# A change to a kernel

A Trainium2 kernel in raw Bass. Each change is traced through the code before it is run; then its result is given, and at the end why.

## The inputs

From the reference program:

~~~python
D_MODEL = 1024
BATCH = 1
SEQ = 2048
DEPTH = 1
CHUNK = 64
EPS = 1e-6
NEG = -1e30
A_HEADS = 8
A_KV_HEADS = 2
A_HEAD_DIM = 64
A_WINDOW = 128
A_WIN_CHUNKS = A_WINDOW // CHUNK
B_HEADS = 8
B_HEAD_DIM = 64
B_KV_RANK = 128
IDX_HEADS = 8
IDX_DIM = 64
TOPK_MAX = 256
Q_BLOCK = 128
REL_BUCKETS = 32
REL_MAX_DIST = 128
N_BIAS_HEADS = A_HEADS + B_HEADS
D_FF = ((-(-8 * D_MODEL // 3)) + 255) // 256 * 256
A_Q_W = A_HEADS * A_HEAD_DIM
A_KV_W = A_KV_HEADS * A_HEAD_DIM
B_Q_W = B_HEADS * B_HEAD_DIM
IDX_Q_W = IDX_HEADS * IDX_DIM
SPLITS = [A_Q_W, A_KV_W, A_KV_W, B_Q_W, B_KV_RANK, IDX_Q_W, IDX_DIM, IDX_HEADS, D_MODEL, D_MODEL]
D_IN = sum(SPLITS)
kernel_name = "hybrid_swa_sink_dsa_gated_trunk"
_drawn_inputs = setup_inputs
def setup_inputs(seed: int = 0) -> dict:
    key = jax.random.key(seed)
    ks = jax.random.split(key, 20)
    f32 = jnp.float32
    def nrm(k, shape, scale):
        return jax.random.normal(k, shape, f32) * scale
    def gain(k, shape):
        return 1.0 + 0.02 * jax.random.normal(k, shape, f32)
    return {
        "x": jax.random.normal(ks[0], (BATCH, SEQ, D_MODEL), f32),
        "norm1_g": gain(ks[1], (DEPTH, D_MODEL)),
        "w_in": nrm(ks[2], (DEPTH, D_MODEL, D_IN), D_MODEL ** -0.5),
        "rel_bias": nrm(ks[3], (REL_BUCKETS, N_BIAS_HEADS), 0.5),
        "sinks": nrm(ks[4], (DEPTH, A_HEADS), 0.5),
        "kv_norm_g": gain(ks[5], (DEPTH, B_KV_RANK)),
        "w_uk": nrm(ks[6], (DEPTH, B_KV_RANK, B_HEAD_DIM), B_KV_RANK ** -0.5),
        "w_uv": nrm(ks[7], (DEPTH, B_KV_RANK, B_HEAD_DIM), B_KV_RANK ** -0.5),
        "w_branch_a": nrm(ks[8], (DEPTH, A_Q_W, D_MODEL), A_Q_W ** -0.5),
        "w_branch_b": nrm(ks[9], (DEPTH, B_Q_W, D_MODEL), B_Q_W ** -0.5),
        "w_out": nrm(ks[10], (DEPTH, D_MODEL, D_MODEL), D_MODEL ** -0.5),
        "norm2_g": gain(ks[11], (DEPTH, D_MODEL)),
        "w_ffn_gate": nrm(ks[12], (DEPTH, D_MODEL, D_FF), D_MODEL ** -0.5),
        "w_ffn_up": nrm(ks[13], (DEPTH, D_MODEL, D_FF), D_MODEL ** -0.5),
        "w_ffn_down": nrm(ks[14], (DEPTH, D_FF, D_MODEL), D_FF ** -0.5),
        "norm_f_g": gain(ks[15], (D_MODEL,)),
    }
def setup_inputs(seed=0):
    import zlib
    import numpy as np
    out = dict(_drawn_inputs(seed))
    spreads = {}
    factors = {'norm1_g': 5.125, 'sinks': 8.0, 'kv_norm_g': 8.0, 'norm2_g': 3.851, 'norm_f_g': 2.862}
    for name, (base, spread) in spreads.items():
        noise = np.random.default_rng([zlib.crc32(name.encode()), seed]).standard_normal(out[name].shape)
        drawn = base * np.exp(spread * noise) if base else spread * noise
        out[name] = __import__('jax').numpy.asarray(drawn.astype(out[name].dtype))
    for name, factor in factors.items():
        out[name] = (out[name] * factor).astype(out[name].dtype)
    return out
~~~

## The kernel

This version passes the check below. Parts that the changes do not touch are left out, as marked.

~~~python
import numpy as np
import concourse.bass as bass
from concourse import mybir
from contextlib import ExitStack
P = 128
ROWS = 512
JT = ROWS // P
HEADS, HD = 8, 64
KVH = 2
NEG = -1e30
EPS = 1e-6
LOWEST = -3e38
SLOTS = 8
# ... lines 14 to 20 left out
    def made(self, sem, key, by=1):
        self.now[sem.name] = self.now.get(sem.name, 0) + by
        self.seen[(sem.name, key)] = self.now[sem.name]
        return by
    def n(self, sem, key):
        return self.known.get((sem.name, key), 1)
def trunk_program(nc, io, known):
# ... lines 28 to 30 left out
    SEQ, D = x.shape[1], x.shape[2]
    DFF = io["w_ffn_gate"].shape[2]
    NB = SEQ // ROWS
    KT = D // P
    ET = HEADS * HD // P
    FT = DFF // P
    TOPK = min(256, SEQ // 4)
    TK = TOPK // P
    PARTS = [range(a, min(a + SLOTS, FT)) for a in range(0, FT, SLOTS)]
    C = Count(known)
    n, made = C.n, C.made
    w_in = io["w_in"][0]
    COL = dict(aq=0, ak=512, av=640, bq=768, lat=1280, iq=1408, ikw=1920, gate=1992)
    with ExitStack() as ctx:
# ... lines 45 to 68 left out
        SS, SQA, SQB, SQC = (new(s, [P, JT], f32) for s in ("SS", "SQA", "SQB", "SQC"))
# ... lines 70 to 106 left out
        KBhi, KBlo = at("KBhi", [P, SEQ], f32r, rX), at("KBlo", [P, SEQ], f32r, rX + 8192)
        VB = at("VB", [P, SEQ // P, P], f32r, rX + 16384)
        AKhi, AKlo = (at(s, [P, KVH, (JT + 1) * P], f32r, rX + 24576 + 5120 * i) for i, s in enumerate(("AKhi", "AKlo")))
        VA = at("VA", [P, JT + 1, KVH, P], f32r, rX + 34816)
        QH = dict(a=at("QA", [P, HEADS, ROWS], f32r, rQ), b=at("QB", [P, HEADS, ROWS], f32r, rM))
# ... lines 112 to 135 left out
        GL = at("GL", [P, 2, 2, ROWS], f32, rM)
        M1 = at("M1", [P, 2, ROWS], f32, rM + 8192)
        MGhi, MGlo = at("MGhi", [P, KT, ROWS], f32r, r3), at("MGlo", [P, KT, ROWS], f32r, r3 + 16384)
        FFhi, FFlo = at("FFhi", [P, SLOTS, ROWS], f32r, r3), at("FFlo", [P, SLOTS, ROWS], f32r, r3 + 16384)
# ... lines 140 to 144 left out
        ftab_ready, ftab_out, tab_in, taba_ready = (sem(s) for s in ("ftab_ready", "ftab_out", "tab_in", "taba_ready"))
# ... lines 146 to 152 left out
        var_ready, std_ready, rinv_ready = sem("var_ready"), sem("std_ready"), sem("rinv_ready")
# ... lines 154 to 161 left out
        a_in, b_in, sc_in = sem("a_in"), sem("b_in"), sem("sc_in")
        relu_ready, score_added, score_ready = sem("relu_ready"), sem("score_added"), sem("score_ready")
        topk_step, dropped, mask_ready = sem("topk_step"), sem("dropped"), sem("mask_ready")
        threshold_set, tiles_counted = sem("threshold_set"), sem("tiles_counted")
        found_ready, tile_signed, big_set, root_loaded = sem("found_ready"), sem("tile_signed"), sem("big_set"), sem("root_loaded")
        gate_ready = sem("gate_ready")
        gate_out = [sem(f"gate_out{i}") for i in range(2)]
        gate_in = [[sem(f"gate_in{i}{s}") for s in "ab"] for i in range(2)]
        masked, negmax, probs, values_done = sem("masked"), sem("negmax"), sem("probs"), sem("values_done")
# ... lines 171 to 175 left out
        gated, merged, m_hi, m_split = sem("gated"), sem("merged"), sem("m_hi"), sem("m_split")
        silu_ready, ff_ready, ff_hi, ff_split = (sem(s) for s in ("silu_ready", "ff_ready", "ff_hi", "ff_split"))
# ... lines 178 to 183 left out
        def bank(key):
# ... lines 185 to 199 left out
        def weights(w, rows, c0, width=P):
            return w[rows[0] * P:(rows[-1] + 1) * P, c0:c0 + width].rearrange("(k p) c -> p k c", p=P)
        def proj_jobs(b, kind, tiles, width=P):
# ... lines 203 to 235 left out
        def units(b, kind):
            return [(b, kind, j, h) for j in range(JT) for h in range(0, HEADS, 4 if kind == "a" else 1)]
# ... lines 238 to 242 left out
        def chunks_of(u):
            b, kind, j, _ = u
            return [(0, LGW)] if kind == "a" else chunks(key_tiles(b, kind, j)[0] * P)
# ... lines 246 to 264 left out
        def probabilities(b, kind, p, h, t):
            i, _, e = pair_heads(b, kind, p)[h]
# ... lines 267 to 277 left out
        def score_times(b):
            times = [first_at(b, "a", p) - 9 for p in range(PAIRS)]
            masks, ring, k = mask_times(b)[PAIRS:], 2 if b else 4, 0
            for p in range(PAIRS):
                for _, u, _ in pair_heads(b, "b", p):
                    for c, w in chunks_of(u):
                        count = len(halves(c, w))
                        for a in range(count):
                            late, soon = masks[k] - (3 if p else 2) - (count - 1 - a), masks[k] - 1
                            times.append(late if k < ring else min(max(late, masks[k - ring]), soon))
                        k += 1
            return rising(times)
# ... lines 290 to 297 left out
        def due(times, i):
            return sum(t == i for t in times)
        FIRST = -9
# ... lines 301 to 324 left out
        first_count = [0]
# ... lines 326 to 334 stand in the diff
            def load_x(b):
# ... lines 336 to 351 left out
            def spill(key):
                kind, b, m = key
                rows = slice(b * ROWS, (b + 1) * ROWS)
                if kind == "iq" and m == 0 and b + 1 < NB:
                    sp.wait_ge(bank_full, n(bank_full, ("xt", b, KT - 1)))
# ... lines 357 to 359 left out
                if kind == "ak":
                    sp.wait_ge(k_ready, n(k_ready, (b, "ak", 2 * KVH - 1)))
                    for i, src in enumerate((AKShi, AKSlo)):
                        made(ak_out, (b, i), 16)
                        sp.dma_start(io["akd"][i, :, :, rows], src[:, :, :].bitcast(f32)).then_inc(ak_out, 16)
# ... lines 365 to 369 left out
                if kind == "bq" and m == 1:
                    sp.wait_ge(k_ready, n(k_ready, (b, "kb", 0)))
                    for i, src in enumerate((KBShi, KBSlo)):
                        made(kb_out, (b, i), 16)
                        sp.dma_start(io["kbd"][i, :, rows], src[:, :].bitcast(f32)).then_inc(kb_out, 16)
                    sp.wait_ge(v_ready, n(v_ready, (b, "vb", 0)))
                    made(vb_out, b, 16)
                    sp.dma_start(io["vbd"][:, b * JT:(b + 1) * JT, :], VBS[:, :, :].bitcast(f32)).then_inc(vb_out, 16)
                if kind == "gate" and m == 2 * KT - 1 and 0 < b < NB - 1:
                    for j in searched(b):
                        spill_scores(b, j)
            def spill_scores(b, j):
                w = width_of(b, j)
# ... lines 383 to 410 stand in the diff
                sp.dma_start(SCD[:, j, 0:w], io["scd"][b, j, :, 0:w]).then_inc(sc_in, 16)
            def load_tables():
                for r in range(2):
                    sp.wait_ge(q_out[r], n(q_out[r], QUERIES[-2 + r]))
                sp.wait_ge(ak_out, n(ak_out, (NB - 1, 1)))
                sp.wait_ge(ftab_out, 256)
                for s, tab in enumerate((TABA, TABB)):
                    skew = bass.AP(io["ft"].tensor, s * HEADS * P * FTW + P - 1, [[FTW - 1, P], [P * FTW, HEADS], [1, BAND]])
                    sp.dma_start(tab[:, :, :], skew).then_inc(tab_in, 16)
            def first_attention(t):
                if t == 22:
                    load_tables()
                if t == 23:
# ... lines 424 to 439 stand in the diff
                if t == 31:
# ... lines 441 to 447 stand in the diff
                k, width = src.shape[1], src.shape[2]
# ... lines 449 to 452 left out
                first_attention(i - PROJ + len(projections(NB - 1)))
# ... lines 454 to 460 left out
                b = key[2] if key[0] == "fd" else key[1]
                LAST = PARTS[-1][0]
                if b + 1 < NB:
# ... lines 464 to 479 stand in the diff
                    sp.dma_start(GFB[:, :], io["norm_f_g"].partition_broadcast(P)).then_inc(gf_in, 16)
                if key == ("fd", LAST, b, 1, len(PARTS[-1]) // 2 - 1):
# ... lines 482 to 484 left out
            for j in range(JT):
                sp.wait_ge(out_done[j], 16 * NB)
        @block.gpsimd
        def _(pool):
            def attend(b, first_job):
                def add_sink(i):
                    u = units(b, "a")[i]
                    h0 = u[3]
                    pool.wait_ge(masked, n(masked, (u, 0)))
                    nc.gpsimd.tensor_tensor(SN[:, i % 4, :], SINK[:, h0:h0 + 4], MX[:, i % 4, :], ALU.subtract
                                            ).then_inc(sink_ready, made(sink_ready, u))
                def whole_sums(kind, q):
                    j, hs = q // 2, slice(4 * (q % 2), 4 * (q % 2) + 4)
                    if kind == "b" and len(chunks_of(units(b, "b")[4 * q])) == 1:
                        return
                    last = (b, "a", 2 * q + 1) if kind == "a" else (units(b, "b")[4 * q + 3], 1)
                    pool.wait_ge(probs, n(probs, last))
                    nc.gpsimd.tensor_tensor(RS[:, j, hs], RS[:, j, hs], ES[:, j, hs], ALU.add
                                            ).then_inc(sums_whole, made(sums_whole, (b, kind, q)))
                if b == 0:
                    pool.wait_ge(ident_in, 16)
                    nc.gpsimd.tensor_tensor(FOLD[:, :], IDENT[:, 0:HD], IDENT[:, HD:P], ALU.add).then_inc(fold_set, 1)
                for i in range(FIRST, len(all_groups(b)) + AFTER):
                    for kind, q in QUADS:
                        if i == quad_end(b, kind, q):
                            whole_sums(kind, q)
                    for u in range(PAIRS // 2):
                        if i == first_at(b, "a", 2 * u + 1) - 6:
                            add_sink(u)
                    if i == first_at(b, "b", 0):
                        split(first_job)
                        split(first_job + 1)
# ... lines 517 to 533 left out
        def _(pe):
# ... lines 535 to 544 left out
            def drained(kind):
                for sem_, key in releases[kind][-len(rings[kind]):]:
                    pe.wait_ge(sem_, n(sem_, key))
# ... lines 548 to 551 left out
            def job(mhi, mlo, release, ready=None, todo=None, owed=0, beside=None):
# ... lines 553 to 558 left out
                for s in range(k):
                    if ready is not None:
                        pe.wait_ge(ready[0], n(ready[0], (*ready[1], s)))
# ... lines 562 to 568 left out
            def branch(b, m, s, beside=None):
# ... lines 570 to 572 left out
                for c in range(2):
# ... lines 574 to 577 left out
                    for e in range(ET):
                        if m + c == 0:
                            pe.wait_ge(os_ready, n(os_ready, (b, s, e)))
                        if beside is not None:
                            beside(c * ET + e)
# ... lines 583 to 589 stand in the diff
                        i = job_no[0]
                        job_no[0] += 1
                        hi, lo = (w[i % 2][:, :, :].rearrange("p (k s) c -> p k (s c)", k=2) for w in (WHI, WLO))
                        pe.wait_ge(w_split, i + 1)
                        for j in range(JT):
                            r = slice(j * P, (j + 1) * P)
                            for kk in range(2):
                                s = 2 * q + kk
                                if half == 0 and j == 0:
                                    pe.wait_ge(ready, n(ready, (b, part[s])))
                                last = three(dst[j][:, :], shi[:, s, r], slo[:, s, r], hi[:, kk, :], lo[:, kk, :],
# ... lines 601 to 606 stand in the diff
                    yield
                    pe.wait_ge(ready, n(ready, (*key[1:], k)))
# ... lines 609 to 611 left out
                yield
# ... lines 613 to 630 left out
            def project(b):
# ... lines 632 to 654 left out
                for s, (kind, m) in enumerate(SECOND):
# ... lines 656 to 663 left out
                    if s == 0:
                        drained("low")
# ... lines 666 to 680 left out
                    if s == KVSLOT:
# ... lines 682 to 686 left out
                        dst = take("bank", v_ready, (b, "vb", 0), ("vb", b))
                        for j in range(JT):
                            last = three(dst[:, j * HD:(j + 1) * HD], LThi[:, j * P:(j + 1) * P], LTlo[:, j * P:(j + 1) * P],
                                         WUVhi[:, :], WUVlo[:, :], True, True)
# ... lines 691 to 698 stand in the diff
                        v, s0, g = tiles * P, (first - b * JT + 1) * P, h0 // (HEADS // KVH)
                        dst = take("logits", masked, (u, 0))
                        for i in range(4):
                            d, q = dst[:, i * BAND:i * BAND + v], QH["a"][:, h0 + i, j * P:(j + 1) * P]
                            nc.tensor.matmul(d, q, AKhi[:, g, s0:s0 + v], start=True, stop=False)
                            last = nc.tensor.matmul(d, q, AKlo[:, g, s0:s0 + v], start=False, stop=True)
                            if i == 3:
# ... lines 706 to 712 stand in the diff
                    for u in units(b, "b"):
                        _, _, j, h0 = u
                        tiles = key_tiles(b, "b", j)[0]
                        q = QH["b"][:, h0, j * P:(j + 1) * P]
                        for c, w in chunks_of(u):
                            dst = take("logits", masked, (u, c)) if b else take("low", masked, (u, c), ("lg", u))
# ... lines 719 to 765 left out
                def out_transposes(kind, j):
# ... lines 767 to 770 left out
                        last = nc.tensor.transpose(dst[:, e, :], ON[j % 2][:, 2 * e:2 * e + 2, :].rearrange("p h d -> p (h d)"),
                                                   IDENT[:, :])
# ... lines 773 to 780 stand in the diff
                        next(scores)
                    if i >= 0:
                        values(*seq[i])
# ... lines 784 to 788 left out
                drained("logits")
# ... lines 790 to 795 left out
                drained("values")
# ... lines 797 to 806 stand in the diff
                            branch(b, m, s)
                rows(("wo",), b, MGhi, MGlo, range(KT), m_split)
                def turn(tiles):
                    dst = [take("low", h_split, (b, 1, k), ("x2t", b, k)) for k in tiles]
# ... lines 811 to 821 left out
                for part in PARTS:
                    for i in part:
                        if i == 0:
                            job(H2hi, H2lo, (silu_ready, (b, i)), ready=(h_split, (b, 1)), beside=turn_more)
# ... lines 826 to 832 stand in the diff
            def full(key):
                act.wait_ge(bank_full, n(bank_full, key))
                return bank(key)
            def root(which):
                act.wait_ge(var_ready, n(var_ready, which))
                nc.scalar.activation(RV[:, :], RV[:, :], ACT.Sqrt).then_inc(std_ready, made(std_ready, which))
# ... lines 839 to 868 left out
            def root_rows(b):
                act.wait_ge(var_ready, n(var_ready, (b, 0)))
                nc.scalar.activation(SS[:, :], SS[:, :], ACT.Sqrt).then_inc(std_ready, made(std_ready, (b, 0)))
# ... lines 872 to 874 left out
            for s in range(2):
                bk = full(("ft", s))
# ... lines 877 to 883 stand in the diff
                        _, _, j, h0 = u
# ... lines 885 to 895 left out
                    for p in range(PAIRS):
# ... lines 897 to 899 left out
                        for s in range(len(chunks_of(heads[0][1]))):
                            for i, u, _ in heads:
                                _, _, j, h0 = u
# ... lines 903 to 908 left out
                def x_copy(kind, q):
                    act.wait_ge(values_done, n(values_done, last_group(b, kind, 2 * q + 1)))
                    if QUADS.index((kind, q)) >= 2:
                        act.wait_ge(trans_full, n(trans_full, ("x", b) + QUADS[QUADS.index((kind, q)) - 2]))
# ... lines 913 to 919 left out
                seq = all_groups(b)
# ... lines 921 to 926 stand in the diff
                        act.wait_ge(trans_full, n(trans_full, key))
                        if i >= 3:
                            act.wait_ge(values_done, n(values_done, (b,) + seq[i - 3]))
# ... lines 930 to 934 left out
                    for _ in range(due(exp_times(b), i)):
                        next(probabilities_)
                    for kind, q in QUADS:
# ... lines 938 to 948 stand in the diff
                for _, j, h, c, w in score_units(b):
                    key = (b, j, h, c)
# ... lines 951 to 988 left out
            def project(b):
                rows = slice(b * ROWS, (b + 1) * ROWS)
# ... lines 991 to 1056 left out
            for b in range(NB):
                project(b)
            for _ in early:
                pass
            for b in range(NB):
# ... lines 1062 to 1082 stand in the diff
                for m in range(KT):
# ... lines 1084 to 1091 stand in the diff
                    act.dma_start(X1[:, j, :], x[0, b * ROWS + j * P:b * ROWS + (j + 1) * P, :]).then_inc(xr_in[j], 16)
                def square(stage, half, j):
                    act.wait_ge(rows_added, n(rows_added, (b, stage, half, j)))
                    if last_square[0] is not None:
# ... lines 1096 to 1100 left out
                def root_row(stage, which, j):
                    act.wait_ge(rows_squared, n(rows_squared, (b, stage, 1, j)))
                    nc.scalar.activation(SS[:, j:j + 1], SQB[:, j:j + 1], ACT.Sqrt, bias=SQC[:, j:j + 1], scale=1.0 / D
                                         ).then_inc(std_ready, made(std_ready, (b, which, j)))
# ... lines 1105 to 1111 stand in the diff
                    nc.scalar.activation(XH[:, j, :], X1[:, j, :], ACT.Copy, scale=SS[:, j:j + 1]
                                         ).then_inc(rows_normed[1], made(rows_normed[1], (b, j)))
                last_square = [None]
                look("wo")
# ... lines 1116 to 1128 left out
                for part in PARTS:
                    for i in part:
                        bk = full(("fg", b, i))
                        if i >= 2:
                            act.wait_ge(ff_ready, n(ff_ready, (b, i - 2)))
# ... lines 1134 to 1153 stand in the diff
            def full(key):
                dve.wait_ge(bank_full, n(bank_full, key))
                return bank(key)
            def reciprocal_std(which, key, width):
                dve.wait_ge(logits_full, n(logits_full, key))
                bk = logits(key)[:, 0:ROWS]
                nc.vector.tensor_scalar(RV[:, :], bk, 1.0 / width, EPS, ALU.mult, ALU.add
                                        ).then_inc(var_ready, made(var_ready, which))
                dve.wait_ge(std_ready, n(std_ready, which))
                nc.vector.reciprocal(RV[:, :], RV[:, :]).then_inc(rinv_ready, made(rinv_ready, which))
                dve.wait_ge(rinv_ready, n(rinv_ready, which))
            def scaled_rows(b):
# ... lines 1166 to 1169 left out
                dve.wait_ge(std_ready, n(std_ready, (b, 0)))
                nc.vector.reciprocal(SS[:, :], SS[:, :]).then_inc(rinv_ready, made(rinv_ready, (b, 0)))
                dve.wait_ge(rinv_ready, n(rinv_ready, (b, 0)))
# ... lines 1173 to 1270 left out
            def attend(b):
                def masks():
                    for p in range(PAIRS):
                        i, u, e0 = pair_heads(b, "a", p)[0]
                        _, _, j, h0 = u
# ... lines 1276 to 1292 left out
                    for p in range(PAIRS):
# ... lines 1294 to 1301 left out
                        for i, u, _ in pair_heads(b, "b", p):
                            j, slot = u[2], i % LGRING[b]
                            for s, (c, cw) in enumerate(chunks_of(u)):
# ... lines 1305 to 1307 left out
                                nc.vector.tensor_tensor_reduce(
                                    LGB[b][slot][:, c:c + cw], scores_bank(u, c)[:, 0:cw], mask_of(b)[:, j, c:c + cw], 1.0,
                                    MXB[:, slot, 0:1] if s else LOWEST, ALU.subtract, ALU.max, MXB[:, slot, s:s + 1]
                                    ).then_inc(masked, made(masked, (u, c)))
                                if s + 1 == len(chunks_of(u)):
                                    dve.wait_ge(masked, n(masked, (u, c)))
# ... lines 1314 to 1327 left out
                def invert(kind, q):
# ... lines 1329 to 1331 left out
                    nc.vector.reciprocal(RS[:, j, hs], RS[:, j, hs]).then_inc(inverted, made(inverted, (b, kind, q)))
# ... lines 1333 to 1336 left out
                seq = all_groups(b)
# ... lines 1338 to 1343 stand in the diff
                        dve.wait_ge(pt_hi, n(pt_hi, key))
                        nc.vector.tensor_tensor(PTlo[r][:, 0:w, :], trans(key)[:, 0:w, :], PThi[r][:, 0:w, :].bitcast(f32),
                                                ALU.subtract).then_inc(pt_ready, made(pt_ready, key))
                        next(ending[0], None)
                    for _ in range(due(mask_times(b), i)):
# ... lines 1349 to 1384 left out
            def project(b):
# ... lines 1386 to 1393 left out
                rows = slice(b * ROWS, (b + 1) * ROWS)
# ... lines 1395 to 1407 left out
                for s, (kind, m) in enumerate(SECOND):
# ... lines 1409 to 1453 left out
                    if b + 1 == NB and s == len(SECOND) - 2:
                        dve.wait_ge(tab_in, 32)
                        for h in range(HEADS):
                            nc.vector.tensor_tensor(TABA[:, h, :], TABA[:, h, :], BANDM[:, :], ALU.add).then_inc(taba_ready, 1)
# ... lines 1458 to 1464 left out
            for b in range(NB):
                project(b)
            for _ in early:
                pass
# ... lines 1469 to 1479 stand in the diff
                    dve.wait_ge(bank_full, n(bank_full, ("br", b, m, s)))
                    bk = branch_bank(b, m, s)
                    if s == 0:
                        if m >= 2:
                            dve.wait_ge(merged, n(merged, (b, m - 2)))
                        nc.vector.tensor_tensor(M1[:, m % 2, :], bk[:, :], GL[:, m % 2, s, :], ALU.mult
                                                ).then_inc(gated, made(gated, (b, m, s)))
                        continue
                    nc.vector.tensor_tensor(bk[:, :], bk[:, :], GL[:, m % 2, s, :], ALU.mult).then_inc(gated, made(gated, (b, m, s)))
                    dve.wait_ge(gated, n(gated, (b, m, s)))
# ... lines 1490 to 1493 left out
                def add_row(stage, before, half, q, j):
                    dve.wait_ge(bank_full, n(bank_full, rows_job(stage, b, half, q, j)))
                    if before is None:
                        dve.wait_ge(xr_in[j], n(xr_in[j], b))
                    else:
                        dve.wait_ge(rows_added, n(rows_added, (b, before, half, j)))
                    c = X1[:, j, half * ROWS:(half + 1) * ROWS]
                    nc.vector.tensor_tensor(c, rows_bank(stage, b, half, j)[:, :], c, ALU.add
                                            ).then_inc(rows_added, made(rows_added, (b, stage, half, j)))
                def half_mean(stage, which):
                    dve.wait_ge(rows_squared, n(rows_squared, (b, stage, 0, JT - 1)))
                    nc.vector.tensor_scalar(SQC[:, :], SQA[:, :], 1.0 / D, EPS, ALU.mult, ALU.add
                                            ).then_inc(var_ready, made(var_ready, (b, which)))
                def inverse(which, j):
                    dve.wait_ge(std_ready, n(std_ready, (b, which, j)))
                    nc.vector.reciprocal(SS[:, j:j + 1], SS[:, j:j + 1]).then_inc(rinv_ready, made(rinv_ready, (b, which, j)))
# ... lines 1510 to 1514 left out
                for j in range(JT + 1):
                    if j < JT:
                        add_row(("wo",), None, 1, KT // 2 - 1, j)
                    if j:
                        inverse(1, j - 1)
                        if j % 2:
                            dve.wait_ge(rinv_ready, n(rinv_ready, (b, 1, j - 1)))
# ... lines 1522 to 1529 left out
                for part in PARTS:
                    for i in part:
                        bk = full(("fu", b, i))
                        dve.wait_ge(silu_ready, n(silu_ready, (b, i)))
                        nc.vector.tensor_tensor(bk[:, :], bk[:, :], SL[:, i % 2, :], ALU.mult
                                                ).then_inc(ff_ready, made(ff_ready, (b, i)))
# ... lines 1536 to 1557 stand in the diff
                        yield
                ending[0] = scaled_out(b)
            for _ in ending[0]:
                pass
# ... lines 1562 to 1567 left out
def _constants():
# ... lines 1569 to 1575 left out
    half = P // 2
# ... lines 1577 to 1582 left out
def build(nc, shapes, known):
    f32 = mybir.dt.float32
    io = {name: nc.dram_tensor(f"in_{name}", shape, f32, kind="ExternalInput").ap() for name, shape in shapes.items()}
    io["out"] = nc.dram_tensor("out_0", shapes["x"], f32, kind="ExternalOutput").ap()
    io["ft"] = nc.dram_tensor("ft", (2 * HEADS, P, FTW), f32).ap()
    seq, d = shapes["x"][1:]
    blocks, tiles = seq // ROWS, seq // P
    io["gates"] = nc.dram_tensor("gates", (blocks, 2 * d // P, P, ROWS), f32).ap()
    io["qsp"] = nc.dram_tensor("qsp", (2, blocks, HEADS // 2, P, 2 * ROWS), f32).ap()
    io["akd"] = nc.dram_tensor("akd", (2, P, KVH, seq), f32).ap()
    io["vad"] = nc.dram_tensor("vad", (P, tiles, KVH * P), f32).ap()
    io["kbd"] = nc.dram_tensor("kbd", (2, P, seq), f32).ap()
    io["vbd"] = nc.dram_tensor("vbd", (P, tiles, P), f32).ap()
    io["scd"] = nc.dram_tensor("scd", (blocks, JT, P, seq), f32).ap()
# ... lines 1597 to 1608 left out
~~~

## The check

Each version is built for the chip and then run in the instruction-level simulator with its race detector on. The run must end, and the outputs must be finite and agree with the reference within bounds. A version can fail by a data race, a semaphore race, a deadlock, NaN or inf, wrong values, a read of memory that it has not written, or a refusal by the build. The simulator fills memory that was never written with NaN and refuses most reads of bytes that still belong to an earlier tile.

## Change 1, to the kernel above

~~~diff
--- before.py
+++ after.py
@@ -326,9 +326,9 @@
         for b in range(NB):
             first_step.append(first_step[-1] + STEPS)
             first_count.append(first_count[-1] + STEPS * len(search_halves(b)[1]))
-        def search_slots(phase, part, half):
+        def search_slots(phase, part, at_):
             last = part is PARTS[-1]
-            return 2 if phase == "wo" else 1 + last if phase == "ff" else 2 if last or half else 3
+            return 2 if phase == "wo" else 2 - at_ % 2 * (not last) if phase == "ff" else 2 if last or at_ else 3
         block = ctx.enter_context(nc.Block())
         @block.sync
         def _(sp):
@@ -383,28 +383,27 @@
                 sp.wait_ge(score_ready, n(score_ready, (b, j)))
                 made(sc_out, (b, j), 16)
                 sp.dma_start(io["scd"][b, j, :, 0:w], SCP[:, j, 0:w]).then_inc(sc_out, 16)
-            def load_window(b):
+            def load_window(b, i):
                 lead = P if b else 0
                 keys = slice(b * ROWS - lead, (b + 1) * ROWS)
-                for i, dst in enumerate((AKhi, AKlo)):
-                    sp.dma_start(dst[:, :, P - lead:].bitcast(f32), io["akd"][i, :, :, keys]).then_inc(a_in, 16)
-                    made(a_in, (b, i), 16)
-                sp.dma_start(VA[:, 1 - lead // P:, :, :].bitcast(f32).rearrange("p j g d -> p j (g d)"),
-                             io["vad"][:, b * JT - lead // P:(b + 1) * JT, :]).then_inc(a_in, 16)
-                made(a_in, (b, 2), 16)
-            def load_keys(b):
+                made(a_in, (b, i), 16)
+                if i < 2:
+                    sp.dma_start((AKhi, AKlo)[i][:, :, P - lead:].bitcast(f32), io["akd"][i, :, :, keys]).then_inc(a_in, 16)
+                else:
+                    sp.dma_start(VA[:, 1 - lead // P:, :, :].bitcast(f32).rearrange("p j g d -> p j (g d)"),
+                                 io["vad"][:, b * JT - lead // P:(b + 1) * JT, :]).then_inc(a_in, 16)
+            def load_keys(b, i):
                 keys = slice(0, (b + 1) * ROWS)
-                for i, dst in enumerate((KBhi, KBlo)):
-                    sp.dma_start(dst[:, keys].bitcast(f32), io["kbd"][i, :, keys]).then_inc(b_in, 16)
-                    made(b_in, (b, i), 16)
-            def load_latent(b):
-                sp.dma_start(VB[:, 0:(b + 1) * JT, :].bitcast(f32), io["vbd"][:, 0:(b + 1) * JT, :]).then_inc(b_in, 16)
-                made(b_in, (b, 2), 16)
-            def load_queries(b, kind):
-                s = a_in if kind == "a" else b_in
-                sp.dma_start(QH[kind][:, :, :].bitcast(f32).rearrange("p (m s) r -> p m (s r)", s=2),
-                             io["qsp"]["ab".index(kind), b].rearrange("m p c -> p m c")).then_inc(s, 16)
-                made(s, (b, 3), 16)
+                made(b_in, (b, i), 16)
+                if i < 2:
+                    sp.dma_start((KBhi, KBlo)[i][:, keys].bitcast(f32), io["kbd"][i, :, keys]).then_inc(b_in, 16)
+                else:
+                    sp.dma_start(VB[:, 0:(b + 1) * JT, :].bitcast(f32), io["vbd"][:, 0:(b + 1) * JT, :]).then_inc(b_in, 16)
+            def load_queries(b, kind, i):
+                s, q = a_in if kind == "a" else b_in, QH[kind][:, 4 * i:4 * i + 4, :].bitcast(f32)
+                made(s, (b, 3 + i), 16)
+                sp.dma_start(q.rearrange("p (m s) r -> p m (s r)", s=2),
+                             io["qsp"]["ab".index(kind), b, 2 * i:2 * i + 2].rearrange("m p c -> p m c")).then_inc(s, 16)
             def load_scores(b, j):
                 w = width_of(b, j)
                 made(sc_in, (b, j), 16)
@@ -424,16 +423,19 @@
                     sp.wait_ge(mask_ready, n(mask_ready, (0, JT - 1)))
                     sp.wait_ge(bank_full, n(bank_full, ("iwt", NB - 1)))
                     sp.wait_ge(va_out, n(va_out, NB - 1))
-                    load_window(0)
+                    for i in range(3):
+                        load_window(0, i)
                 if t == 24:
                     sp.wait_ge(kb_out, n(kb_out, (NB - 1, 1)))
                     sp.wait_ge(vb_out, n(vb_out, NB - 1))
-                    load_latent(0)
+                    load_keys(0, 2)
                 if t == 28:
                     sp.wait_ge(logits_full, n(logits_full, ("idx",) + score_units(NB - 1)[-1][0:4]))
-                    load_queries(0, "a")
+                    load_queries(0, "a", 0)
+                    load_queries(0, "a", 1)
                 if t == 29:
-                    load_keys(0)
+                    load_keys(0, 0)
+                    load_keys(0, 1)
                     spill_scores(NB - 1, 0)
                 if t == 30:
                     spill_scores(NB - 1, 1)
@@ -441,7 +443,8 @@
                     spill_scores(NB - 1, 2)
                 if t == 32:
                     spill_scores(NB - 1, 3)
-                    load_queries(0, "b")
+                    load_queries(0, "b", 0)
+                    load_queries(0, "b", 1)
             load_x(0)
             LAG, PROJ = 6, NB * len(projections(0))
             for i, (key, src) in enumerate(JOBS):
@@ -464,16 +467,16 @@
                     if key[0] == "br" and key[3] and key[2] < KT:
                         sp.wait_ge(bank_full, n(bank_full, ("br", b, 0, 0)))
                         load_scores(b + 1, key[2] // 2)
-                    if key == ("fd", LAST, b, 0, 2):
-                        sp.wait_ge(mask_ready, n(mask_ready, (b + 1, JT - 1)))
-                        load_window(b + 1)
-                    if key == ("fd", LAST, b, 1, 0):
+                    if key[0] in ("fg", "fu") and key[2] in range(LAST + 3, FT):
+                        k = 2 * (key[2] - LAST - 3) + (key[0] == "fu")
+                        if k == 0:
+                            sp.wait_ge(mask_ready, n(mask_ready, (b + 1, JT - 1)))
+                        (load_window if k < 3 else load_keys)(b + 1, k % 3)
+                    if key in (("fd", LAST, b, 0, 2), ("fd", LAST, b, 1, 0)):
                         sp.wait_ge(bank_full, n(bank_full, ("fu", b, FT - 1)))
-                        load_queries(b + 1, "a")
-                    if key == ("fd", LAST, b, 1, 2):
-                        load_keys(b + 1)
-                        load_latent(b + 1)
-                        load_queries(b + 1, "b")
+                        load_queries(b + 1, "a", key[3])
+                    if key in (("fd", LAST, b, 1, 1), ("fd", LAST, b, 1, 2)):
+                        load_queries(b + 1, "b", key[4] - 1)
                 if key == ("fg", b, LAST + 2):
                     sp.wait_ge(bank_full, n(bank_full, rows_job(("fd", PARTS[-2][0]), b, 1, len(PARTS[-2]) // 2 - 1, JT - 1)))
                     made(gf_in, b, 16)
@@ -583,7 +586,7 @@
                         last = three(dst[:, :], hi[:, e, c * P:(c + 1) * P], lo[:, e, c * P:(c + 1) * P], OThi[s][:, e, :],
                                      OTlo[s][:, e, :], e == 0, e == ET - 1)
                     last.then_inc(bank_full, made(bank_full, ("br", b, m + c, s)))
-            def rows(stage, b, shi, slo, part, ready):
+            def rows(stage, b, shi, slo, part, ready, beside=iter(())):
                 for half in range(D // ROWS):
                     dst = [take("bank" if half else "low", rows_added, (b, stage, half, j), (*stage, b, half, j)) for j in range(JT)]
                     for q in range(len(part) // 2):
@@ -601,6 +604,8 @@
                                              s == 0, s == len(part) - 1)
                             if j == JT - 1 or q == len(part) // 2 - 1:
                                 last.then_inc(bank_full, made(bank_full, rows_job(stage, b, half, q, j)))
+                            if half and (q, j) >= (len(part) // 2 - 2, 2):
+                                next(beside, None)
             def square_sums(key, squares, ready, release):
                 dst = take("logits", *release)[:, 0:ROWS]
                 for k in range(squares.shape[1]):
@@ -691,8 +696,7 @@
                         last.then_inc(bank_full, made(bank_full, ("vb", b)))
             def attend(b):
                 def queries_keys():
-                    pe.wait_ge(a_in, n(a_in, (b, 2)))
-                    pe.wait_ge(a_in, n(a_in, (b, 3)))
+                    pe.wait_ge(a_in, n(a_in, (b, 4)))
                     for u in units(b, "a"):
                         _, _, j, h0 = u
                         tiles, first = key_tiles(b, "a", j)
@@ -706,7 +710,7 @@
                                 last.then_inc(logits_full, made(logits_full, (u, 0)))
                             if i % 2:
                                 yield
-                    pe.wait_ge(b_in, n(b_in, (b, 3)))
+                    pe.wait_ge(b_in, n(b_in, (b, 4)))
                     pe.wait_ge(tab_in, 32)
                     if b == 0:
                         drained("logits")
@@ -773,8 +777,14 @@
                     last.then_inc(trans_full, made(trans_full, ("on", b, kind, j)))
                 seq = all_groups(b)
                 scores = queries_keys()
+                drained("low")
+                for i in range(FIRST, -2):
+                    for _ in range(due(score_times(b), i)):
+                        next(scores)
+                    yield
+                drained("bank")
                 pe.wait_ge(fold_set, 1)
-                for i in range(FIRST, len(seq)):
+                for i in range(-2, len(seq)):
                     if 0 <= i + 2 < len(seq):
                         transposes(*seq[i + 2])
                     for _ in range(due(score_times(b), i)):
@@ -797,10 +807,10 @@
                 drained("trans")
             for b in range(NB):
                 project(b)
+            ahead = [iter(())]
             for b in range(NB):
-                drained("bank")
-                drained("low")
-                attend(b)
+                for _ in ahead[0] if b else attend(b):
+                    pass
                 for m in range(0, KT, 2):
                     for s in range(2):
                         if m or s:
@@ -826,7 +836,11 @@
                         else:
                             job(H2hi, H2lo, (silu_ready, (b, i)))
                         job(H2hi, H2lo, (ff_split, (b, i)))
-                    rows(("fd", part[0]), b, FFhi, FFlo, part, ff_split)
+                    if part is PARTS[-1] and b + 1 < NB:
+                        ahead[0] = attend(b + 1)
+                        rows(("fd", part[0]), b, FFhi, FFlo, part, ff_split, ahead[0])
+                    else:
+                        rows(("fd", part[0]), b, FFhi, FFlo, part, ff_split)
         @block.scalar
         def _(act):
             SCALE = HD ** -0.5
@@ -877,7 +891,7 @@
                 nc.scalar.copy(FT16[:, s, :], bk[0:HEADS, 0:FTW]).then_inc(ftab_ready, made(ftab_ready, s))
             nc.scalar.copy(WUKhi[:, :], WU[:, 0:2 * HD]).then_inc(wu_hi, 1)
             nc.scalar.copy(WUVhi[:, :], WU[:, 2 * HD:3 * HD]).then_inc(wu_hi, 1)
-            def attend(b, load_gates):
+            def attend(b):
                 def exps():
                     for p in range(PAIRS):
                         i, u, e0 = pair_heads(b, "a", p)[0]
@@ -921,6 +935,8 @@
                 probabilities_ = exps()
                 free = 14 if b > 1 else 11
                 for i in range(FIRST, len(seq) + AFTER):
+                    if i == -2:
+                        yield
                     if 0 <= i < len(seq):
                         key = (b,) + seq[i]
                         r, w = (n(pt_hi, key) - 1) % 3, 2 * len(groups(*key[0:3])[key[3]])
@@ -938,11 +954,21 @@
                         if i == quad_end(b, kind, q) + 2:
                             x_copy(kind, q)
                     if i == len(seq) - 2:
-                        load_gates()
+                        load_gates(b)
                     e = i - end_at(b, "b", free) - 1
                     if 0 <= e < ET:
                         act.wait_ge(trans_full, n(trans_full, last_group(b, "b", free)))
                         split_head(b, 0, e)
+            def load_gate(b, m, s):
+                if m >= 2:
+                    act.wait_ge(gated, n(gated, (b, m - 2, s)))
+                act.dma_start(GL[:, m % 2, s, :], io["gates"][b, s * KT + m]).then_inc(gate_in[m % 2][s], 16)
+                made(gate_in[m % 2][s], (b, m), 16)
+            def load_gates(b):
+                act.wait_ge(masked, n(masked, (units(b, "b")[-1], chunks_of(units(b, "b")[-1])[-1][0])))
+                for m in range(2):
+                    for s in range(2):
+                        load_gate(b, m, s)
             def split_head(b, s, e):
                 nc.scalar.copy(OThi[s][:, e, :], (OTA, OTB)[s][:, e, :]).then_inc(oh_ready, made(oh_ready, (b, s, e)))
             def relus(b):
@@ -1062,21 +1088,13 @@
                 if b == 0:
                     for r in range(2):
                         act.wait_ge(gate_out[r], 16 * NB * KT)
+                    ahead = [attend(0)]
                 found = counts(b + 1) if b + 1 < NB else iter(())
-                def look(phase, part=None, half=0):
-                    for _ in range(search_slots(phase, part, half)):
+                def look(phase, part=None, at_=0):
+                    for _ in range(search_slots(phase, part, at_)):
                         next(found, None)
-                def load_gate(m, s):
-                    if m >= 2:
-                        act.wait_ge(gated, n(gated, (b, m - 2, s)))
-                    act.dma_start(GL[:, m % 2, s, :], io["gates"][b, s * KT + m]).then_inc(gate_in[m % 2][s], 16)
-                    made(gate_in[m % 2][s], (b, m), 16)
-                def load_gates():
-                    act.wait_ge(masked, n(masked, (units(b, "b")[-1], chunks_of(units(b, "b")[-1])[-1][0])))
-                    for m in range(2):
-                        for s in range(2):
-                            load_gate(m, s)
-                attend(b, load_gates)
+                for _ in ahead[0]:
+                    pass
                 act.wait_ge(ot_ready, n(ot_ready, (b, "b", JT - 1)))
                 for e in range(ET):
                     split_head(b, 1, e)
@@ -1084,8 +1102,8 @@
                     act.wait_ge(merged, n(merged, (b, m)))
                     nc.scalar.copy(MGhi[:, m, :], branch_bank(b, m, 1)[:, :]).then_inc(m_hi, made(m_hi, (b, m)))
                     if m + 2 < KT:
-                        load_gate(m + 2, 0)
-                        load_gate(m + 2, 1)
+                        load_gate(b, m + 2, 0)
+                        load_gate(b, m + 2, 1)
                 act.wait_ge(bank_full, n(bank_full, ("br", b, KT - 1, 1)))
                 for j in range(JT):
                     made(xr_in[j], b, 16)
@@ -1105,7 +1123,7 @@
                 def load_root(which):
                     act.wait_ge(var_ready, n(var_ready, (b, which)))
                     if b or which > 1:
-                        act.wait_ge(root_loaded, n(root_loaded, (b, 1) if which > 1 else (b - 1, 2)))
+                        act.wait_ge(root_loaded, n(root_loaded, (b, 1) if which > 1 else (b - 1, 1)))
                     nc.scalar.activation(ROOT[:, :], SQC[:, 0:1], ACT.Sqrt).then_inc(root_loaded, made(root_loaded, (b, which)))
                 def scale_row(j):
                     act.wait_ge(rinv_ready, n(rinv_ready, (b, 1, j)))
@@ -1134,20 +1152,23 @@
                         nc.scalar.activation(SL[:, i % 2, :], bk[:, :], ACT.Silu).then_inc(silu_ready, made(silu_ready, (b, i)))
                         act.wait_ge(ff_ready, n(ff_ready, (b, i)))
                         nc.scalar.copy(FFhi[:, i - part[0], :], bank(("fu", b, i))[:, :]).then_inc(ff_hi, made(ff_hi, (b, i)))
-                        look("ff", part)
+                        look("ff", part, i)
                     look("fd", part)
                     if part is PARTS[-1]:
                         for half in range(D // ROWS):
-                            if half:
+                            if half and b + 1 == NB:
                                 load_root(2)
+                            elif half:
+                                for _ in found:
+                                    pass
+                                ahead[0] = attend(b + 1)
+                                next(ahead[0])
                             for j in range(JT):
                                 square(("fd", part[0]), half, j)
                                 if half:
                                     root_row(("fd", part[0]), 2, j)
                     else:
                         look("fd", part, 1)
-                for _ in found:
-                    pass
         @block.vector
         def _(dve):
             SCALE = HD ** -0.5
@@ -1338,6 +1359,8 @@
                 maxima = masks()
                 free = 14 if b > 1 else 11
                 for i in range(FIRST, len(seq) + AFTER):
+                    if i == -2:
+                        yield
                     if 0 <= i < len(seq):
                         key = (b,) + seq[i]
                         r, w = (n(pt_hi, key) - 1) % 3, 2 * len(groups(*key[0:3])[key[3]])
@@ -1469,11 +1492,13 @@
             for b in range(NB):
                 if b == 0:
                     dve.wait_ge(sc_out, n(sc_out, (NB - 1, JT - 1)))
-                dve.wait_ge(taba_ready, HEADS)
-                attend(b)
+                    dve.wait_ge(taba_ready, HEADS)
+                    ahead = [attend(0)]
+                for _ in ahead[0]:
+                    pass
                 found = search(b + 1) if b + 1 < NB else iter(())
-                def look(phase, part=None, half=0):
-                    for _ in range(search_slots(phase, part, half)):
+                def look(phase, part=None, at_=0):
+                    for _ in range(search_slots(phase, part, at_)):
                         next(found, None)
                 for m, s in BRANCHES:
                     dve.wait_ge(gate_in[m % 2][s], n(gate_in[m % 2][s], (b, m)))
@@ -1536,22 +1561,24 @@
                         dve.wait_ge(ff_hi, n(ff_hi, (b, i)))
                         nc.vector.tensor_tensor(FFlo[:, i - part[0], :], bk[:, :], FFhi[:, i - part[0], :].bitcast(f32),
                                                 ALU.subtract).then_inc(ff_split, made(ff_split, (b, i)))
-                        look("ff", part)
+                        look("ff", part, i)
                     for half in range(D // ROWS):
                         if half == 0 or part is not PARTS[-1]:
                             look("fd", part, half)
                         if half and part is PARTS[-1]:
                             half_mean(("fd", part[0]), 2)
+                            for _ in found:
+                                pass
+                            if b + 1 < NB:
+                                ahead[0] = attend(b + 1)
+                                next(ahead[0])
                         for j in range(JT):
                             add_row(("fd", part[0]), before, half, len(part) // 2 - 1, j)
                     before = ("fd", part[0])
-                for _ in found:
-                    pass
-                for j in range(JT):
-                    inverse(2, j)
                 def scaled_out(b):
                     dve.wait_ge(gf_in, n(gf_in, b))
                     for j in range(JT):
+                        inverse(2, j)
                         dve.wait_ge(rinv_ready, n(rinv_ready, (b, 2, j)))
                         nc.vector.scalar_tensor_tensor(X1[:, j, :], X1[:, j, :], SS[:, j:j + 1], GFB[:, :], ALU.mult, ALU.mult
                                                        ).then_inc(y_ready, made(y_ready, (b, j)))
~~~

### Trace

1. Hunks in order.
   - `search_slots`: new rule for the "ff" slots.
   - SP loaders: split per index into AKhi/AKlo/VA, KBhi/KBlo/VB and half-queries; they count on `a_in` and `b_in`.
   - `first_attention`: calls the split loaders.
   - SP job loop: window and keys move to fg/fu 19..21, queries to the fd jobs.
   - PE `rows`: gains `beside`. PE waits move to `(b, 4)`. PE `attend` becomes a generator with its own `drained("low")` and, later, `drained("bank")`.
   - ACT and DVE `attend`: yield at i == -2, and run early inside the last fd half.
   - ACT gate loaders: moved out and given `b`.
   - `load_root(2)`: only in the last block, with the `root_loaded` key that `load_root(1)` waits for changed.
   - DVE `inverse(2, j)`: moves into `scaled_out`.

2. Constants. `D_FF` is 2731 rounded up to 2816, so FT = 22. PARTS are 0..7, 8..15 and 16..21, and LAST = 16. `range(LAST + 3, FT)` is 19, 20, 21, and `k` takes 0..5. k = 0, 1, 2 gives `load_window(b+1, 0..2)`; k = 3, 4, 5 gives `load_keys(b+1, 0..2)`. Every index is reached once.

3. `a_in` and `b_in` counts. For b+1, `a_in` gets window 0, 1, 2 and then queries with `key[3]` = 0 and 1, keys 3 and 4. `b_in` gets keys 0, 1, 2 and then `key[4] - 1` = 0 and 1, again 3 and 4. In block 0 VB comes first (key 2), then 0, 1, then 3, 4. Key 4 is last in both cases, five DMAs of 16, or 80 per block. The Trainium skill says that only the full sum shows that all data has landed. `n(.., (b, 4))` is that full sum, since the next block's increments come after PE's use. Closed.

4. Query shapes. `QH[:, 4*i:4*i+4, :]` is [128, 4, 512], regrouped to [128, 2, 1024]. The source `2*i:2*i+2` is [2, 128, 1024], rearranged to [128, 2, 1024]. They match, and both halves cover all eight heads.

5. Does SP block at fg 19 on `mask_ready(b+1, JT-1)` before the search can end? Slots before: ff 8 + 8, fd 5 + 5, last part 12, last fd half 0 2, which is 40 plus the wo slots. That sufficed, because SP held the later fd jobs behind the same wait. Slots now up to tile 18: part 0 is 4*2 + 4*1 = 12, part 1 is 12, fd 5 + 5, tiles 16..18 give 6: again 40 plus wo. ACT makes the same calls. The work needed before the block is tile 18's, and its weights precede fg 19 in the job order. No cycle.

6. Do the moved loads hit live bytes? The window went in before the `fu` FT-1 wait in the old code too, gated by the mask. The keys at rX..rX+24576 used to follow that wait and now do not. Which other tensors share rX is in lines left out, so no overlap with H2 can be shown. `load_queries` keeps the `fu` wait at both "a" keys, and the "b" halves follow on the same queue.

7. PE interleave. With six tiles, q runs 0..2 and `(q, j) >= (1, 2)` gives (1,2), (1,3), (2,0), (2,1), (2,2), (2,3): six `next` calls. `attend` yields for i = -9..-3, seven times, so i = -3 runs after `rows`, in `for _ in ahead[0]`. The first `next` comes after all four "low" takes of half 0, so `drained("low")` waits for `rows_added` of half 0. Half 1 sits on "bank", and `drained("bank")` precedes the first transposes at i = -2. The logits therefore never meet undrained fd sums on the drained rings.

8. Deadlock between the engines' early parts? DVE emits masks up to i = -3 before `add_row` of half 1. They wait on PE scores, which score_times places before their masks. PE's half 1 matmuls have no wait of their own for a DVE result beyond their bank takes, and `drained("bank")` comes only after i = -3. ACT runs its early part and then its squares, which wait for `rows_added` of half 1 from DVE. Pool splits the last jobs before its own `attend(b+1)`. The queries for "b" are issued by SP at fd (1,1) and (1,2). No closing edge appears; ring depths of the early exps are in left-out lines.

9. The removed `load_root(2)` carried `act.wait_ge(var_ready, (b, 2))`. Does `root_row` still find SQC ready? `half_mean` writes SQC on DVE, followed in program order by early masks and `add_row(.., 1, .., j)`. ACT's `square` waits for `rows_added` of half 1, and `root_row` waits for that square's `rows_squared`. So the order rests on a later DVE instruction's completion. The Trainium skill describes the VectorE queue as strict FIFO. Its warning concerns a same-engine read of fresh data; here the reader is another engine, behind a completion increment of a later DVE instruction. This orders the values; it is indirect.

10. SQA in block b+1: `square` of wo half 0 overwrites what `half_mean(b, 2)` read. It waits for `rows_added`, a later DVE increment, so the same reasoning applies.

11. `root_loaded`: `load_root(1)` waits for `(b-1, 1)`, which every block makes; `load_root(2)` in the last block waits for `(b, 1)`. The key `(b-1, 2)` is no longer named. Consistent.

12. `inverse(2, j)` in `scaled_out`: `ending[0]` is set after `next(ahead[0])`, and `next(ending[0], None)` occurs only for i >= 0. Each `inverse` waits `std_ready(b, 2, j)`, which ACT makes right after its squares and before resuming at i = -2. SS is next written by the following block's wo rows, and SP's output store waits are emitted after the query loads. X1 is scaled after `rinv_ready`. The last block drains `ending[0]` explicitly.

13. ACT `load_gates(b)` and `load_gate(b, m, s)` have the same waits; GL aliases QB, and the `masked` wait on the last "b" unit still precedes it. `taba_ready` waited once in block 0 stays satisfied.

14. Early writes by DVE and ACT of logits and probabilities while PE still reads FFhi/FFlo at r3: the addresses of those buffers are in left-out lines, so no overlap is shown.

15. Weighing. The riskiest new access is ACT's read of SQC without its `var_ready` wait; `act.wait_ge(rows_added, ...)` on a later DVE instruction closes it. Unseen aliases at rX and r3 remain. Nothing printed fails, so the forecast is that it passes, with a data race as the main alternative.

Verdict before the run: it passes the check (chance of passing: 66 in 100).

### Result

The version deadlocked.

~~~text
DeadlockException: Deadlock detected!
simulate(): machine quiescent with 50 timeline(s) still parked — deadlock:
  core 0 I-11494: parked on SemWait { wait: SyncWait { sync_type: semaphore, id: 177, ant_name: Some("masked"), wait_mode: sem_ge_imm, wait_value: Some(44), wait_reg: None }, receive_overhead_ns: 29 }
  core 0 I-2518: parked on SemWait { wait: SyncWait { sync_type: semaphore, id: 177, ant_name: Some("masked"), wait_mode: sem_ge_imm, wait_value: Some(44), wait_reg: None }, receive_overhead_ns: 35 }
[cut]
~~~

## Trying a fix

Both printed waits want `masked` at 44; the other parked timelines are cut. Block 0 makes 8 + 32 = 40 increments, so 44 is block 1's fourth "a" unit, made by DVE. The change moved `inverse(2, j)` into the lazy `scaled_out(b)`. That generator keeps its own `b`, but `inverse` reads the loop's `b`. It first runs at i = 0 of `attend(1)`, when the loop has reached b = 1, so it waits for `std_ready` (1, 2, 0) instead of (0, 2, 0). ACT makes that only at the end of block 1, which needs this attention. DVE stops before the fourth mask, likely due later. The repair must give `inverse` the finished block's index; passing it keeps the deferred inversion. The other printed deferred helpers, such as `load_gates(b)`, already take `b`.

~~~diff
--- before.py
+++ after.py
@@ -1530,5 +1530,5 @@
                     nc.vector.tensor_scalar(SQC[:, :], SQA[:, :], 1.0 / D, EPS, ALU.mult, ALU.add
                                             ).then_inc(var_ready, made(var_ready, (b, which)))
-                def inverse(which, j):
+                def inverse(which, j, b=b):
                     dve.wait_ge(std_ready, n(std_ready, (b, which, j)))
                     nc.vector.reciprocal(SS[:, j:j + 1], SS[:, j:j + 1]).then_inc(rinv_ready, made(rinv_ready, (b, which, j)))
@@ -1579,5 +1579,5 @@
                     dve.wait_ge(gf_in, n(gf_in, b))
                     for j in range(JT):
-                        inverse(2, j)
+                        inverse(2, j, b)
                         dve.wait_ge(rinv_ready, n(rinv_ready, (b, 2, j)))
                         nc.vector.scalar_tensor_tensor(X1[:, j, :], X1[:, j, :], SS[:, j:j + 1], GFB[:, :], ALU.mult, ALU.mult
~~~

`inverse` now waits for `std_ready` (b, 2, j), which ACT makes before it resumes its attention, and it makes the `rinv_ready` key that `scaled_out` waits for. No count total changes. The deadlock hid everything after it: the earlier loads into rX, the early writes beside FFhi and FFlo, and `root_row` reading SQC without its own `var_ready` wait. Those could show as a data race, but nothing printed proves one, so a pass is more likely. Chance of passing: 77 in 100.

The patched version passed the check.

The run confirms that the late-read `b` in `inverse` was the fault, and the patch cures it; the patched version was not run on a chip. It gives up no overlap and keeps the deferred inversion. The count 8 + 32 = 40 takes one chunk per "b" unit in block 0, and the place of the fourth mask is marked likely: both rest on left-out lines. The `b=b` default alone was not tested. The try says that the deadlock hid the earlier loads into rX, the early writes beside `FFhi` and `FFlo`, and the SQC read. That is false for block 0: DVE waits for `pt_hi` at i = 0 before it resumes the ending, and ACT makes that only after its last squares and `root_row` calls of block 0, so these accesses came before the stop. The deadlock hid only those of the later blocks. The printed lines show no other place to mend.

## Why change 1 failed

The rule is Python's late binding, visible in the code: a nested function reads an enclosing loop's variable with the value it has at the call. In the kernel before change 1, `inverse(2, j)` ran in the loop body before `b` advanced. A chip run would hang too: the Trainium skill's page on debugging hangs lists unsatisfiable semaphore waits as a cause. Not run on a chip.

The trace in hindsight. Step 12 went wrong: "Each `inverse` waits `std_ready(b, 2, j)`, which ACT makes right after its squares". It took the `b` inside `inverse` for the generator's `b`. The printed `def inverse(which, j):` takes no block, while `def scaled_out(b):` has its own, and the step itself noted that the generator runs only for i >= 0 of the resumed `attend`. Its remark that the last block drains `ending[0]` explicitly is true, but that is the one ending where the two values of `b` agree.

Step 8's "No closing edge appears" looked only at the early part and missed the DVE to ACT to DVE edge after the resume. Step 11 checked keys for `root_loaded`, but no step did so for `rinv_ready`. Its increment takes the loop's `b` too, so the key `(0, 2, j)` is never made, and the key of each later block is first made by the ending of the block before it.

Step 12's "X1 is scaled after `rinv_ready`" is therefore false as well: before the last block, that wait names a key which the generator's own reciprocal does not make. Step 15's "Nothing printed fails" was false, since the helper, the generator and the waits that close the cycle are all printed.

The SQC read of step 9 stands unchanged in the patched version.

To carry over. When a helper's call moves into a generator that is resumed in a later loop trip, check every loop variable the helper reads without taking it as a parameter, and work out the wait key with the value it has at the resume.
